# A change to a kernel

A Trainium2 kernel in raw Bass. Each change is traced through the code before it is run; then its result is given, and at the end why.

## The inputs

From the reference program:

~~~python
D_MODEL = 1024
BATCH = 1
SEQ = 256
DEPTH = 2
CHUNK = 64
N_MIXERS = 4
N_A = len(range(0, DEPTH, N_MIXERS))
N_B = len(range(1, DEPTH, N_MIXERS))
N_C = len(range(2, DEPTH, N_MIXERS))
N_D = len(range(3, DEPTH, N_MIXERS))
EPS = 1e-6
Q_BLOCK = 128
MLA_HEADS = 16
MLA_NOPE = 64
MLA_ROPE = 32
MLA_QK = MLA_NOPE + MLA_ROPE
MLA_V = 64
MLA_Q_RANK = 384
MLA_KV_RANK = 256
ROPE_BASE = 10000.0
ML_HEADS = 4
ML_QK = D_MODEL // 8
ML_V = D_MODEL // 4
GATE_CAP = 15.0
GLA_HEADS = 4
GLA_K = D_MODEL // 8
GLA_V = D_MODEL // 4
GLA_GATE_RANK = 16
GLA_TAU = 16.0
CONV_WIDTH = 31
D_FF = 4 * D_MODEL
N_A_LAYERS = DEPTH // 2
N_B_LAYERS = DEPTH - N_A_LAYERS
D_FF_2 = 2816
CONV_WIDTH_2 = 3
N_HEADS = 16
N_KV_GROUPS = 4
HEADS_PER_GROUP = N_HEADS // N_KV_GROUPS
HEAD_DIM = D_MODEL // N_HEADS
N_BRANCH = 3
CMP_BLOCK = 32
CMP_STRIDE = 16
CMP_HIDDEN = 2 * HEAD_DIM
SLC_BLOCK = 64
N_SELECT = 16
WINDOW = 512
N_BUCKETS = 32
MAX_EXACT = N_BUCKETS // 2
MAX_DISTANCE = 4096
NEG = -1e30
def setup_inputs(seed=0):
    out = dict(first_inputs(seed))
    for name, value in second_inputs(seed + 1).items():
        if name != "x":
            out[name + "_2"] = value
    return out
def setup_inputs(seed=0):
    import zlib
    import numpy as np
    out = dict(_drawn_inputs(seed))
    spreads = {}
    factors = {'norm_mix': 2.83,
     'mla_q_norm': 8.0,
     'mla_kv_norm': 8.0,
     'mla_q_gain': 8.0,
     'mla_k_gain': 8.0,
     'mlstm_head_norm': 6.938,
     'ffn1_norm_2': 8.0,
     'mix_norm_2': 3.63,
     'ffn2_norm_2': 21.486,
     'attn_q_norm_2': 27.336,
     'kv_norm_2': 26.603,
     'k_norm_2': 23.448,
     'cmp_pe_k_2': 106.845,
     'cmp_pe_v_2': 199.555,
     'rel_bias_2': 29.062}
    for name, (base, spread) in spreads.items():
        noise = np.random.default_rng([zlib.crc32(name.encode()), seed]).standard_normal(out[name].shape)
        drawn = base * np.exp(spread * noise) if base else spread * noise
        out[name] = __import__('jax').numpy.asarray(drawn.astype(out[name].dtype))
    for name, factor in factors.items():
        out[name] = (out[name] * factor).astype(out[name].dtype)
    return out
~~~

## The kernel

This version passes the check below. Parts that the changes do not touch are left out, as marked.

~~~python
from contextlib import ExitStack
import numpy as np
import concourse.bass as bass
from concourse import mybir
F32 = mybir.dt.float32
F32R = mybir.dt.float32r
ACT = mybir.ActivationFunctionType
ALU = mybir.AluOpType
AX_X = mybir.AxisListType.X
P = 128
S = 256
TB = S // P
D = 1024
KD = D // P
# ... lines 15 to 17 left out
BANK = 512
# ... lines 19 to 21 left out
H, NOPE, ROPE, VD = 16, 64, 32, 64
# ... lines 23 to 25 left out
MH, MQK, MV = 4, 128, 256
GATE_CAP = 15.0
FF1 = 4096 // P
FF2 = 2816 // P
FF2_TILES = -(-FF2 // BLK)
TAPS = 3
G, HG, DH = 4, 4, 64
NC, CSTRIDE, CBLOCK = 15, 16, 32
NC0 = 7
BUCKETS = 32
STAGES = [
    ("dq", 3, 3), ("dkv", 2, 2), ("kr", 1, 1), ("uk", 2, 4), ("uq", 5, 6), ("uv", 2, 4), ("wo_a", 8, 8),
    ("up_0", 32, 32), ("down_0", 32, 8),
    ("mgate", 2, 2), ("mqk", 8, 8), ("mv", 8, 4), ("mo", 8, 4), ("wo_m", 8, 8),
    ("up_1", 32, 32), ("down_1", 32, 8),
    ("glu_0", 44, 44), ("out_0", 24, 8), ("cin", 24, 24), ("cout", 8, 8), ("glu_1", 44, 44), ("out_1", 24, 8),
    ("kv", 8, 4), ("kvc", 4, 4), ("glu_2", 44, 44), ("out_2", 24, 8),
# ... lines 43 to 51 left out
for _name, _n in [("mix_0", 8), ("ffn_0", 8), ("mix_1", 8), ("ffn_1", 8), ("pre_0", 8), ("mid_0", 8), ("post_0", 8),
                  ("kvn", 8), ("pre_1", 8), ("mid_1", 8), ("post_1", 8), ("q_norm", KQ), ("kv_norm", KKV),
# ... lines 54 to 66 left out
def constants():
# ... lines 68 to 71 left out
    put("blockdiag", np.kron(np.eye(2), np.ones((DH, DH))))
    put("causal", np.triu(np.ones((P, P))))
    put("select", np.kron(np.eye(MH), np.ones((1, P))))
# ... lines 75 to 90 left out
    put("groups", np.kron(np.eye(G), np.ones((NC, 1))))
# ... lines 92 to 96 left out
def build(nc, x_in, tiles, vecs, rows, consts, rel_bias, w1c_k, w1c_v, w2c_k, w2c_v, y_out):
    ctx = ExitStack()
    with ctx:
# ... lines 100 to 112 left out
        con = sb("con", [P, N_CONST])
        ones = sb("ones", [P, P])
# ... lines 115 to 128 left out
        with nc.sbuf_tensor("os", [P, KD * 2 * S], F32R) as os_:
            pass
        bias = sb("bias", [P, H * S])
        with nc.sbuf_tensor("w1c_all", [P, 2 * 16 * P], F32) as w1c_all:
            pass
        xs = sb("xs", [P, KD * 2 * S], F32R)
        sb("apart_h", [P, 128])
        with nc.sbuf_tensor("hs", [P, FF1 * 2 * S], F32R) as hs:
# ... lines 137 to 140 left out
        psum = ctx.enter_context(nc.psum_tensor("psum", [P, 8 * BANK], F32))
        def bank(b, a=0, z=BANK, p=slice(None)):
            return psum[p, b * BANK + a:b * BANK + z]
        def const(name, a, z, p=slice(None)):
# ... lines 145 to 153 left out
        vec_loaded, loaded = sem("vec_loaded"), sem("loaded")
# ... lines 155 to 179 left out
            sem(f"c_{n}") for n in ("loaded", "loaded2", "sqd", "sum", "std", "bias", "gelu", "kc", "kcsqd", "kcss", "kcstdd"))
# ... lines 181 to 188 left out
        for name, _, outs in STAGES:
            half0[name], hid0[name], sil0[name] = n_half, n_hid, n_sil
            kind = name.split("_")[0]
            if kind == "up":
                n_half += outs
            n_hid += {"up": outs, "glu": outs // 2, "cin": outs // 3}.get(kind, 0)
            n_sil += {"glu": outs // 2}.get(kind, 0)
# ... lines 196 to 217 left out
        HEAD_SQ = [(k_tok[:, tb * 1024:(tb + 1) * 1024], NOPE, 2 * H + tb * H) for tb in range(TB)] + [(kr_tok, ROPE, 4 * H)]
# ... lines 219 to 268 left out
        c_at = FF2 * 2 * S
# ... lines 270 to 275 left out
        def by_step(ap, odd):
            return ap.rearrange("p (c n o) -> p n c o", n=STEPS, o=2)[:, :, :, odd]
# ... lines 278 to 301 left out
        NORMS = ["mix_0", "cq", "ffn_0", "mix_1", "ffn_1", "pre_0", "mid_0", "post_0", "kvn", "mid_1", "post_1"]
        NEXT = dict(zip(RES, NORMS[2:]))
        TO_ROWS = [n for n in NORMS if n not in ("cq", "mid_1")]
        TO_COLUMNS = ["mix_0", "cq", "mix_1", "kvn", "mid_1"]
# ... lines 306 to 313 left out
        for name in ["mix_0", "cq", "o_a", "ffn_0", "mix_1", "o_m", "ffn_1", "pre_0", "mid_0", "post_0", "kvn", "pre_1", "mid_1",
# ... lines 315 to 317 left out
        SQ0 = {"mix_0": 0, "cq": KD} | {name: KD + 1 + KD * j for j, name in enumerate(RES)}
# ... lines 319 to 321 left out
        SIDE = 384
# ... lines 323 to 358 left out
        def _(pool):
            pool.memset(ones[:, :], 1.0).then_inc(const_ready, 1)
# ... lines 361 to 383 left out
            for j in range(2):
                pool.tensor_copy(qkT[j][QK:QK + TB, :], const("onehot", 0, 2 * S, slice(QK, QK + TB))).then_inc(a_rows, 1)
# ... lines 386 to 423 left out
        def _(act):
# ... lines 425 to 440 left out
            def split_x(dst, src, gain):
                act.activation(dst, src, ACT.Copy, scale=gain).then_inc(xhi_ready, 1)
# ... lines 443 to 445 left out
            def residual_one(name):
                t0, o0, gain = TILE0[name], OUT0[name], VEC[NEXT[name]]
                act.preload_act_table(ACT.Sqrt)
                with act.Fori(0, KD // 4) as i:
                    for u in range(4):
                        xo = at(x, i * (4 * S) + u * S, S)
                        act.wait_ge(out_read, i * 4 + (o0 + u + 1))
                        split_x(at(xs, i * (8 * S) + u * 2 * S, S), xo, at(vec, i * 4 + (gain + u), 1))
                        act.activation(sq[u][:, :], xo, ACT.Square).then_inc(sq_ready, 1)
                        split(t0 + u + RING, i)
            def residual(name, per, outs=KD, between=None):
# ... lines 457 to 460 left out
                def four(i):
                    for u in range(4):
                        for j in range(per):
                            split(t0 + u * per + j + RING, i * per)
                        if not last:
                            act.wait_ge(x_ready, i * 4 + (x0 + u + 1))
                            split_x(at(xs, i * (8 * S) + u * 2 * S, S), at(x, i * (4 * S) + u * S, S), at(vec, i * 4 + (gain + u), 1))
                            act.activation(sq[u][:, :], at(x, i * (4 * S) + u * S, S), ACT.Square).then_inc(sq_ready, 1)
                        if between:
                            between(i * 4 + u)
                if not last:
                    act.preload_act_table(ACT.Sqrt)
                if last or between:
                    for i in range(outs // 4):
                        four(i)
                else:
                    with act.Fori(0, outs // 4) as i:
# ... lines 478 to 489 left out
            def glu(name, between=None):
                t0, o0 = TILE0[name], OUT0[name]
                between = between or {}
                def four(i):
                    for u in range(4):
# ... lines 495 to 501 left out
                        if isinstance(i, int) and i * 4 + u in between:
                            between[i * 4 + u]()
                peeled = max(between, default=-1) // 4 + 1
# ... lines 505 to 507 left out
                with act.Fori(peeled, FF2 // 2) as i:
# ... lines 509 to 519 left out
            def mla():
# ... lines 521 to 523 left out
                root("mix_0")
                used("dq", 3, 1)
                for k in range(KQ + KKV):
                    act.wait_ge(out_read, OUT0["dq"] + k + 1)
                    gain = VEC["q_norm"] + k if k < KQ else VEC["kv_norm"] + k - KQ
                    split_x(hi_part(os_, k), cqf[:, k * S:(k + 1) * S], vec[:, gain:gain + 1])
                    if k >= KQ:
                        split(TILE0["dkv"] + k - KQ + RING)
# ... lines 532 to 536 left out
                def squares(n):
                    src = HEAD_SQ[n][0]
                    if n >= 3:
                        act.wait_ge(head_sum, n - 2)
                    act.activation(mscr[n % 3][:, 0:src.shape[-1]], src, ACT.Square).then_inc(head_sq, 1)
# ... lines 542 to 558 left out
                def turned(i, u):
                    act.wait_ge(a_turn, i * 4 + (u + 1))
                    act.activation(qkT[u % 2][0:QK, :], bank(turn_bank[u % 2], 0, 512, slice(0, QK)), ACT.Copy).then_inc(a_qkT, 1)
# ... lines 562 to 584 left out
            def out_hi(name, chunks=range(KD), gain=None):
                for k in chunks:
                    act.wait_ge(o_turn[name], k + 1)
                    act.activation(hi_part(os_, k), bank(out_bank(name, k), 0, S), ACT.Copy,
                                   scale=1.0 if gain is None else vec[:, gain + k:gain + k + 1]).then_inc(xhi_ready, 1)
            def mlstm():
                root("mix_1")
                used("mgate", 2)
                used("mqk", 2)
# ... lines 594 to 599 left out
                act.activation(m_tf, m_nb, ACT.Ln, bias=ones[0:MH, 0:1]).then_inc(m_tanh, 1)
                used("mqk", 8, 2)
# ... lines 602 to 627 left out
                between = {("mv", 1): [floors, lambda: exps(0)], ("mv", 2): [lambda: exps(1)], ("mv", 3): [lambda: exps(2)],
# ... lines 629 to 632 left out
                for name in ("mv", "mo"):
                    for j in range(8):
# ... lines 635 to 637 left out
                        for step in between.get((name, j), []):
                            step()
                out_hi("o_m", range(4, KD), VEC["head_norm"])
            def nsa_kv():
                root("kvn")
                for k in range(KD):
                    used("kv", k + 1, k)
                    split_x(hi_part(os_, k), x[:, k * S:(k + 1) * S], vec[:, VEC["pre_1"] + k:VEC["pre_1"] + k + 1])
# ... lines 646 to 652 left out
            def other_rows(o):
                act.wait_ge(c_swap, o + 1)
                blk, g = c_blk[o // 2], 2 * (o % 2)
                act.activation(blk[0:DH, :, g + 1], by_step(bank(6 + o % 2, 0, S, slice(0, DH)), 0), ACT.Copy)
                act.activation(blk[DH:P, :, g], by_step(bank(6 + o % 2, 0, S, slice(DH, P)), 1), ACT.Copy).then_inc(c_swapped, 1)
# ... lines 658 to 765 left out
            for k in range(KD):
                act.wait_ge(x_loaded[k // 2], 16)
                split_x(hi_part(xs, k), x[:, k * S:(k + 1) * S], vec[:, VEC["mix_0"] + k:VEC["mix_0"] + k + 1])
# ... lines 769 to 797 left out
            glu("glu_2", {u: lambda u=u: early(u) for u in range(8)} |
# ... lines 799 to 804 left out
            residual("out_2", FF2_TILES, between=bias_rows)
# ... lines 806 to 811 left out
        def _(dve):
# ... lines 813 to 840 left out
            def rest_x(dst, src, gain, hi, count):
                dve.wait_ge(xhi_ready, count)
                dve.scalar_tensor_tensor(out=dst, in0=src, scalar=gain, in1=hi_of(hi), op0=ALU.mult, op1=ALU.subtract).then_inc(xs_ready, 1)
# ... lines 844 to 847 left out
            def plain(name, outs, dst, p=slice(None), lo=False, between=None):
                for o in range(outs):
                    dve.wait_ge(tile_done, TILE0[name] + o + 1)
                    b = 7 if (name, o) == ("dkv", 1) else (OUT0[name] + o) % 4
# ... lines 852 to 854 left out
                    if between and o in between:
                        between[o]()
            def narrow(name, width, out_bank=None):
                b = OUT0[name] % 4
                dve.wait_ge(tile_done, TILE0[name] + 1)
                dve.tensor_copy(fsum[b][0:width, :], bank(out_bank or b, 0, S, slice(0, width))).then_inc(out_read, 1)
            def token_major(name, outs, dst, tiles_, col=0, each=lambda t: None):
                for o in range(outs):
# ... lines 863 to 867 left out
                    src = bank((OUT0[name] + o) % 4)
                    if len(d.shape) == 3:
                        src = src.rearrange("p (n d) -> p n d", d=DH)
                    dve.tensor_scalar(d, src, rstd[:, col + o % 2:col + o % 2 + 1], None, ALU.mult).then_inc(out_read, 1)
                    if o + 1 == outs or tiles_(o + 1) > tiles_(o):
                        take_lo(TILE0[name] + tiles_(o) - 1 + RING)
                        each(tiles_(o) - 1)
            def residual_one(name):
                t0, o0, norm_ = TILE0[name], OUT0[name], NEXT[name]
                if name != "cout":
                    dve.wait_ge(lo_ready, t0 + RING)
                for o in range(KD):
# ... lines 880 to 884 left out
                    rest_x(lo_part(xs, o), xo, vec[:, VEC[norm_] + o:VEC[norm_] + o + 1], hi_part(xs, o), XS0[norm_] + o + 1)
                    dve.wait_ge(sq_ready, SQ0[name] + o + 1)
                    dve.wait_ge(ssq_ready, SSQ0[norm_] + o + 1)
                    dve.tensor_tensor(ssq[:, :], ssq[:, :], sq[o % 4][:, :], ALU.add).then_inc(ssq_ready, 1)
                take_lo(t0 + KD - 1 + RING)
            def residual(name, per):
                t0, o0 = TILE0[name], OUT0[name]
                x0 = KD * SCALED.index(name)
                def four(i):
                    for u in range(4):
# ... lines 895 to 906 left out
                        if name in NEXT:
                            chunk = i * (8 * S) + u * 2 * S
                            norm_ = NEXT[name]
                            rest_x(at(xs, chunk + S, S), xo, at(vec, i * 4 + (VEC[norm_] + u), 1), at(xs, chunk, S),
                                   i * 4 + (XS0[norm_] + u + 1))
                        take_lo(t0 + u * per + per - 1 + RING, i * per)
                        if name in NEXT:
                            dve.wait_ge(sq_ready, i * 4 + (SQ0[name] + u + 1))
                            dve.wait_ge(ssq_ready, i * 4 + (SSQ0[norm_] + u + 1))
# ... lines 916 to 922 left out
            def h_lo(name, src, chunk, count):
                dve.wait_ge(hhi_ready, count)
                dve.tensor_tensor(at(hs, chunk + S, S), src, hi_of(at(hs, chunk, S)), ALU.subtract).then_inc(hs_ready, 1)
# ... lines 926 to 935 left out
            def glu(name, between=None):
                t0, o0, h0 = TILE0[name], OUT0[name], hid0[name]
                between = between or {}
                def four(i):
                    for u in range(4):
# ... lines 941 to 952 left out
                        if isinstance(i, int) and i * 4 + u in between:
                            between[i * 4 + u]()
                peeled = max(between, default=-1) // 4 + 1
                for i in range(peeled):
                    four(i)
                with dve.Fori(peeled, FF2 // 2) as i:
# ... lines 959 to 992 left out
            def out_lo(name, chunks=range(KD), gain=None):
                for k in chunks:
                    dve.wait_ge(xhi_ready, XS0[name] + k + 1)
                    dve.scalar_tensor_tensor(out=lo_part(os_, k), in0=bank(out_bank(name, k), 0, S),
                                             scalar=1.0 if gain is None else vec[:, gain + k:gain + k + 1],
                                             in1=hi_of(hi_part(os_, k)), op0=ALU.mult, op1=ALU.subtract).then_inc(xs_ready, 1)
            def mla():
                plain("dq", 3, lambda o: cqf[:, o * S:(o + 1) * S], lo=True)
                plain("dkv", 2, lambda o: cqf[:, (KQ + o) * S:(KQ + o + 1) * S])
                for k in (3, 4, 0, 1, 2):
                    if k == 0:
                        take_lo(TILE0["dkv"] + RING)
                        narrow("kr", ROPE)
                    g = VEC["q_norm"] + k if k < KQ else VEC["kv_norm"] + k - KQ
                    rest_x(lo_part(os_, k), cqf[:, k * S:(k + 1) * S], vec[:, g:g + 1], hi_part(os_, k), XS0["cq"] + k + 1)
# ... lines 1008 to 1015 left out
                def head_sums(n):
                    src, d, first = HEAD_SQ[n]
                    w = src.shape[-1]
# ... lines 1019 to 1021 left out
                def up_kv(name, dst, g):
                    for tb in range(TB):
# ... lines 1024 to 1027 left out
                        src = bank((OUT0[name] + 2 * g + tb) % 4)
                        if name == "uv":
                            d, src = v3[:, tb * H + 8 * g:tb * H + 8 * g + 8, 0:VD], src.rearrange("p (n c) -> p n c", c=VD)
                        else:
                            d = dst[:, tb * n + g * 512:tb * n + (g + 1) * 512]
                        dve.tensor_scalar(d, src, rstd[:, col:col + 1], None, ALU.mult).then_inc(out_read, 1)
# ... lines 1034 to 1043 left out
                dve.tensor_scalar(bias_row[:, :], bank(6, 0, 2 * S, slice(0, H)), -1.0, None, ALU.mult).then_inc(bias_done, 1)
# ... lines 1045 to 1101 left out
            def mlstm():
# ... lines 1103 to 1105 left out
                for o, (dst, b) in enumerate(((m_ti, "b_i"), (m_tf, "b_f"))):
                    k = OUT0["mgate"] + o
                    dve.wait_ge(tile_done, TILE0["mgate"] + o + 1)
                    dve.tensor_tensor(dst, bank(k % 4, 0, S, slice(0, MH)), rb[0:MH, :], ALU.mult).then_inc(out_read, 1)
# ... lines 1110 to 1122 left out
                plain("mqk", 8, lambda o: m_qk[:, o * S:(o + 1) * S], lo=True, between={4: decays, 5: stabilizers})
# ... lines 1124 to 1187 left out
            def nsa_kv():
                def pre(k):
                    g = VEC["pre_1"] + k
                    rest_x(lo_part(os_, k), x[:, k * S:(k + 1) * S], vec[:, g:g + 1], hi_part(os_, k), XS0["pre_1"] + k + 1)
# ... lines 1192 to 1206 left out
                for o in range(4):
# ... lines 1208 to 1212 left out
                    for e, own in enumerate((g, g + 1)):
                        rows = slice(e * DH, (e + 1) * DH)
# ... lines 1215 to 1228 left out
            def keys_turned():
# ... lines 1230 to 1237 left out
            def compressed():
# ... lines 1239 to 1244 left out
                for e in range(2):
                    rows = slice(e * DH, (e + 1) * DH)
# ... lines 1247 to 1252 left out
                dve.tensor_tensor(vc[0:n, :].rearrange("p (g d) -> p g d", g=G),
                                  bank(7, 0, DH, slice(0, n)).unsqueeze(1).to_broadcast([n, G, DH]),
                                  const("groups", 0, G, slice(0, n)).unsqueeze(2).to_broadcast([n, G, DH]), ALU.mult).then_inc(c_end, 1)
            def nsa():
# ... lines 1257 to 1296 left out
                def compressed_turned(g):
                    src = psum[0:G * NC, 0:4 * BANK].rearrange("p (b c) -> p b c", b=4)[:, :, SIDE:]
                    dve.tensor_copy(n_cpT[0:G * NC, :].rearrange("p (b c) -> p b c", b=4), src).then_inc(n_cTs, 1)
                def compressed_scales(g):
                    dve.wait_ge(n_cexp, 2 * g + 2)
                    mine = slice(8 * g, 8 * g + 8)
# ... lines 1303 to 1309 left out
                def compressed_outputs(g, tb):
                    if g:
                        dve.wait_ge(n_oo, 4)
                    src = psum[:, 0:4 * BANK].rearrange("p (b c) -> p b c", b=4)[:, :, SIDE:].rearrange("p b (e d) -> p b e d", e=2)
                    dve.tensor_tensor(n_oc[:, tb * 512:(tb + 1) * 512].rearrange("p (b e d) -> p b e d", b=4, e=2), src,
# ... lines 1315 to 1383 left out
            for k in range(KD):
                g = VEC["mix_0"] + k
                rest_x(lo_part(xs, k), x[:, k * S:(k + 1) * S], vec[:, g:g + 1], hi_part(xs, k), k + 1)
# ... lines 1387 to 1401 left out
            norm("mix_0")
# ... lines 1403 to 1407 left out
            norm("mix_1")
# ... lines 1409 to 1422 left out
            norm("kvn")
            nsa_kv()
            glu("glu_2", {0: keys, 6: keys_turned, 11: compression_bias, 17: compressed})
            residual("out_2", FF2_TILES)
            norm("mid_1")
            nsa()
            residual_one("wo_n")
            norm("post_1")
            glu("glu_3")
            residual("out_3", FF2_TILES)
        @block.tensor
        def _(pe):
            def odd_matmul(b=7):
                pe.matmul(bank(b, 448, 508), const("blockdiag", 0, P), ones[:, 0:60], start=True, stop=True)
            def narrow_product(out_bank, lhs, k, src, first, last, inside=None):
                s, c = lhs
                x_hi, x_lo = src[:, k * 2 * S:k * 2 * S + S], src[:, k * 2 * S + S:(k + 1) * 2 * S]
                out = bank(out_bank, 0, S)
                pe.matmul(out, w_hi[s][:, c:c + P], x_hi, start=first, stop=False)
                pe.matmul(out, w_hi[s][:, c:c + P], x_lo, start=False, stop=False)
                if inside:
                    inside()
                return pe.matmul(out, w_lo[s][:, c:c + P], x_hi, start=False, stop=last)
            def sums(name):
                if name == "cq":
                    pe.wait_ge(cq_added, 1)
                    for tb in range(TB):
                        for k, col in ((0, 4), (KQ, 6)):
                            ins = pe.matmul(bank(STAT, col + tb, col + tb + 1), ASQ[:, k * S + tb * P:k * S + (tb + 1) * P], ones[:, 0:1],
                                            start=True, stop=True)
                else:
                    pe.wait_ge(ssq_ready, SSQ0[name] + KD + 1)
                    if name == "mix_0":
                        pe.wait_ge(const_ready, 3)
                    if name in TO_ROWS:
                        ins = pe.matmul(bank(RB, 0, S), ones[:, :], ssq[:, :], start=True, stop=True)
                    if name in TO_COLUMNS:
# ... lines 1460 to 1466 stand in the diff
                    side = (name, u) == ("dkv", 1)
                    s, b = (t0 + u) % RING, 7 if side else (o0 + u) % 4
                    pe.wait_ge(lo_ready, i * 4 + (t0 + u + 1))
                    if not side and not (isinstance(i, int) and o0 + u + 4 * i < 4):
                        pe.wait_ge(out_read, i * 4 + (o0 + u - 3))
# ... lines 1472 to 1478 stand in the diff
                    pe.wait_ge(out_read, o0 + 1 - 3)
                    for k in range(KD):
                        pe.wait_ge(xs_ready, XS0[xs_name] + k + 1)
                        if norm_ and k == KD - 1:
                            sums(norm_)
                        for u in range(2):
                            ins = narrow_product((o0 + u) % 4, ((t0 + u) % RING, k * P), k, src, k == 0, k == KD - 1)
                            if k == KD - 1:
                                ins.then_inc(tile_done, 1)
                head = outs if outs < 16 else outs % 8 or 8
                while head <= max(between, default=0):
                    head += 8
                paired = norm_ is not None and outs > 1 and name != "dq"
                if paired:
                    two()
                if odd:
                    odd_matmul()
                for u in range(2 if paired else 0, head):
                    one(u, 0, u == 0)
                    if u in between:
                        between[u]()
                    if norm_ and not paired and u == norm_at:
                        sums(norm_)
                if head < outs:
                    with pe.Fori(0, (outs - head) // 8) as i:
                        for u in range(8):
                            one(head + u, i * 2)
            def residual(name, per, chunks, src, ready):
                t0, o0 = TILE0[name], OUT0[name]
                for o in range(KD):
                    pe.wait_ge(out_read, o0 + o - 3)
                    for j in range(per):
                        t = t0 + o * per + j
                        pe.wait_ge(lo_ready, t + 1)
                        for k in range(min(BLK, chunks - j * BLK)):
                            c = j * BLK + k
                            if o == 0:
                                pe.wait_ge(*ready(c))
                            ins = narrow_product((o0 + o) % 4, (t % RING, k * P), c, src, c == 0, c == chunks - 1)
                        ins.then_inc(tile_done, 1)
            def residual_one(name, src, ready, between=None, odds=True):
                between = between or {}
                t0, o0 = TILE0[name], OUT0[name]
                def chunk(o, c, inside=None):
# ... lines 1523 to 1525 left out
                    ins = narrow_product((o0 + o) % 4, ((t0 + o) % RING, c * P), c, src, c == 0, c == KD - 1, inside)
                    if c == KD - 1:
                        ins.then_inc(tile_done, 1)
                for c in range(KD):
# ... lines 1530 to 1532 left out
                    if c in between:
                        between[c]()
                for o in range(2, KD):
                    for c in range(KD):
                        chunk(o, c, odd_matmul if odds and (o, c) == (2, 0) else None)
                        if odds and o == 2 and c in (2, 4):
                            odd_matmul()
            def token_major(name, groups, chunks, k0=0, xs_name=None, src=xs, norm_=None, between=None):
                t0, o0 = TILE0[name], OUT0[name]
                for n in range(groups * chunks):
                    g, c = divmod(n, chunks)
                    s, col = (t0 + n // 2) % RING, n % 2 * 512
                    pe.wait_ge(lo_ready, t0 + n // 2 + 1)
                    if c == 0:
                        pe.wait_ge(out_read, o0 + 2 * g + 1 - 3)
                    if xs_name and g == 0:
                        pe.wait_ge(xs_ready, XS0[xs_name] + 1 + ((k0 + c + KKV) % (KQ + KKV) if xs_name == "cq" else k0 + c))
                    for tb in range(TB):
                        x_hi, x_lo = (src[:, (k0 + c) * 2 * S + part_ * S + tb * P:][:, 0:P] for part_ in range(2))
                        out = bank((o0 + 2 * g + tb) % 4)
                        pe.matmul(out, x_hi, w_hi[s][:, col:col + 512], start=c == 0, stop=False)
                        pe.matmul(out, x_hi, w_lo[s][:, col:col + 512], start=False, stop=False)
                        ins = pe.matmul(out, x_lo, w_hi[s][:, col:col + 512], start=False, stop=c == chunks - 1)
                    if n % 2 == 1 or n == groups * chunks - 1:
                        ins.then_inc(tile_done, 1)
                    if norm_ and n == chunks // 2:
                        sums(norm_)
                    if between and n in between:
                        between[n]()
            def turn_narrow(name, width):
                pe.wait_ge(out_read, OUT0[name] + 1)
                f = fsum[OUT0[name] % 4][0:width, :]
                for tb in range(TB):
                    ins = pe.transpose(bank(7, tb * width, (tb + 1) * width), f[:, tb * P:(tb + 1) * P], const("ident", 0, width, slice(0, width)))
                return ins
            def turn_outputs(name, src, ready, chunks=range(KD)):
                pe.wait_ge(*ready)
                for k in chunks:
                    if name == "o_n":
                        pe.wait_ge(n_oo, k + 1)
                        if k >= 4:
                            pe.wait_ge(*((n_od, 11 + k) if k < 6 else (xs_ready, XS0[name] + k - 3)))
                    elif name == "o_m" and k >= 3:
                        pe.wait_ge(xs_ready, XS0[name] + k - 2)
                    for tb in range(TB):
                        ins = pe.transpose(bank(out_bank(name, k), tb * P, (tb + 1) * P), src[:, tb * D + k * P:tb * D + (k + 1) * P], ident)
# ... lines 1579 to 1585 stand in the diff
                  .then_inc(row_ready, 1)
                token_major("uk", 2, KKV, KQ, "cq", os_, "cq", {0: lambda: turn_narrow("kr", ROPE).then_inc(a_rope, 1)})
                token_major("uq", 3, KQ, 0, "cq", os_)
                token_major("uv", 2, KKV, KQ, None, os_)
                def turn(i, u):
                    if u % 2 == 0:
                        pe.wait_ge(a_st, i * 2 + (u // 2 + 1))
                    if not (isinstance(i, int) and 4 * i + u < 2):
                        pe.wait_ge(a_qkT, i * 4 + (u - 1))
                    for n, src in enumerate((q_st, k_st)):
                        src = src[u // 2].rearrange("p (t h d) -> p t h d", t=TB, h=2)
                        for tb in range(TB):
                            at_ = (n * TB + tb) * P
                            ins = pe.transpose(bank(turn_bank[u % 2], at_, at_ + P, slice(0, QK)), src[:, tb, u % 2, :], ident)
                    ins.then_inc(a_turn, 1)
                def scores(i, u):
                    pe.wait_ge(a_qkT, i * 4 + (u + 1))
                    if not (isinstance(i, int) and 4 * i + u < 2):
                        pe.wait_ge(a_exp, i * 8 + 2 * (u - 1))
                    qk, b = qkT[u % 2][0:QK + TB, :], score_bank[u % 2]
                    pe.matmul(bank(b, 0, P), qk[:, 0:P], qk[:, S:S + P], start=True, stop=True)
                    pe.matmul(bank(b, P, 3 * P), qk[:, P:S], qk[:, S:2 * S], start=True, stop=True).then_inc(a_s, 1)
                def turn_probs(i, u):
                    pe.wait_ge(a_exp, i * 8 + 2 * (u + 1))
                    if not (isinstance(i, int) and 4 * i + u < 2):
                        pe.wait_ge(a_pTs, i * 4 + (u - 1))
                    for n in range(3):
                        ins = pe.transpose(bank(4 + u % 2, n * P, (n + 1) * P), prob[u % 2][:, n * P:(n + 1) * P], ident)
                    ins.then_inc(a_pT, 1)
                def values(i, u):
                    pe.wait_ge(a_pTs, i * 4 + (u + 1))
                    if not (isinstance(i, int) and 4 * i + u < 2):
                        pe.wait_ge(a_o, i * 4 + (u - 1))
                    b, pT = 6 + u % 2, probT[u % 2]
                    v = [at(v_tok, i * (4 * (VD + 1)) + (tb * H + u) * (VD + 1), VD + 1) for tb in range(TB)]
                    pe.matmul(bank(b, 0, VD + 1), pT[:, 0:P], v[0], start=True, stop=True)
                    pe.matmul(bank(b, P, P + VD + 1), pT[:, P:2 * P], v[0], start=True, stop=False)
                    pe.matmul(bank(b, P, P + VD + 1), pT[:, 2 * P:3 * P], v[1], start=False, stop=True).then_inc(a_pv, 1)
# ... lines 1624 to 1632 left out
                warm(8, 6)
# ... lines 1634 to 1639 left out
                    if done == H - 2:
                        pe.wait_ge(a_exp, 2 * H)
                        turn_outputs("o_a", o_tok, (a_o, 8), range(2, 4))
                    if done == H - 1:
                        pe.wait_ge(a_pTs, H)
                        turn_outputs("o_a", o_tok, (a_o, 12), range(4, 6))
                heads_loop(pe, lambda i, u: ahead(turn, i, u, 3), lambda i, u: ahead(scores, i, u, 2), values,
                           lambda i, u: ahead(turn_probs, i, u, 1), outputs_turned)
            def mlstm():
                def turn_rows():
                    pe.wait_ge(m_rows, 1)
                    for n, src in enumerate((m_a, m_nm)):
                        for tb in range(TB):
                            col = (n * TB + tb) * MH
                            ins = pe.transpose(bank(7, col, col + MH), src[:, tb * P:(tb + 1) * P], con[0:MH, CONST["ident"]:CONST["ident"] + MH])
                    ins.then_inc(m_at, 1)
                def scores(h):
                    if h >= 2:
                        pe.wait_ge(m_logw, h - 1)
                    pe.matmul(bank(4 + h % 2, 0, S), const("select", h * P, (h + 1) * P, slice(0, MH)), m_ng, start=True, stop=True)\
                      .then_inc(m_bcd, 1)
                    if h == 1:
                        pe.wait_ge(m_cols, 1)
                    if h >= 2:
                        pe.wait_ge(m_ptd, h - 1)
                    q, k = (m_qk[:, (n * MH + h) * S:(n * MH + h + 1) * S] for n in range(2))
                    pe.matmul(bank(6 + h % 2, 0, S), k[:, 0:P], q, start=True, stop=True)
                    pe.matmul(bank(6 + h % 2, S, S + P), k[:, P:S], q[:, P:S], start=True, stop=True).then_inc(m_st, 1)
                def numerators(h):
                    if h == 0:
                        pe.wait_ge(m_one_, 1)
                        pe.wait_ge(m_ptd, MH)
                    else:
                        pe.wait_ge(m_hd, max(h - 1, 1))
                    pe.wait_ge(out_read, OUT0["mv"] + (2 if h < 2 else 4))
                    b, w = 4 + 2 * (h % 2), m_w[h]
                    v = [m_v[:, (tb * MH + h) * (MV + 1):(tb * MH + h + 1) * (MV + 1)] for tb in range(TB)]
                    pe.matmul(bank(b, 0, MV + 1), w[:, 0:P], v[0], start=True, stop=True)
# ... lines 1678 to 1684 stand in the diff
                                                  5: lambda: numerators(3), 13: lambda: turn_outputs("o_m", m_h, (m_gated, 1), range(3)),
                                                  14: lambda: turn_outputs("o_m", m_h, (m_gated, 1), [3])})
            def nsa_kv():
                token_major("kv", 2, KD, 0, "kvn", xs, "kvn")
                feature("kvc", 4, "kvn", between={u: lambda u=u: swap_rows(u - 1) for u in range(1, 4)})
            def swap_rows(o):
                pe.wait_ge(c_flat_, o + 1)
                if o >= 2:
                    pe.wait_ge(c_swapped, o - 1)
                pe.matmul(bank(6 + o % 2, 0, S), c_turned_rows, c_flat[o], start=True, stop=True).then_inc(c_swap, 1)
            def keys_turned():
                pe.wait_ge(c_kn, 1)
                pe.wait_ge(c_swapped, 4)
                for b in range(4):
                    for tb in range(TB):
                        ins = pe.transpose(bank(6 + b // 2, b % 2 * S + tb * P, b % 2 * S + (tb + 1) * P),
                                           kn_tok[:, tb * 512 + b * P:tb * 512 + (b + 1) * P], ident)
                ins.then_inc(c_kt, 1)
            def compress():
                pe.wait_ge(c_loaded, 16 * 8)
                pe.wait_ge(out_read, OUT0["kvc"] + 4)
                for j in range(2):
                    for n in range(CBLOCK // 2):
                        w = w1c[j][:, n * P:(n + 1) * P]
                        blk = c_blk[j][:, n % STEPS, :, n // STEPS:n // STEPS + NC]
                        ins = pe.matmul(bank(4, j * P, j * P + (G + 1) * NC), w, blk, start=n == 0, stop=n == CBLOCK // 2 - 1)
                ins.then_inc(c_hd, 1)
            def compressed():
                pe.wait_ge(c_loaded2, 16 * 2)
                pe.wait_ge(c_gelu, 1)
                pe.wait_ge(c_kT, 2)
                pe.matmul(bank(6, 0, G * NC), w2c[0], c_hid[0], start=True, stop=True).then_inc(c_kc, 1)
                pe.wait_ge(c_gelu, 2)
                pe.matmul(bank(7, 0, DH, slice(0, G * NC)), c_hid[1], w2c[1][:, 0:DH], start=True, stop=True).then_inc(c_vcd, 1)
            def compressed_sums():
                pe.wait_ge(c_kcsqd, 1)
                pe.matmul(bank(5, 64, 64 + G * NC), const("blockdiag", 0, P), c_kcsq, start=True, stop=True).then_inc(c_kcss, 1)
            def nsa():
# ... lines 1723 to 1739 left out
                def compressed_turn(g):
                    pe.wait_ge(n_cexp, 2 * g + 2)
                    for tb in range(TB):
                        for j in range(2):
                            cols = (2 * g + j) * G * NC
                            pe.transpose(bank(2 * tb + j, SIDE, BANK, slice(0, G * NC)), n_cl[tb][:, cols:cols + G * NC], ident)
# ... lines 1746 to 1750 left out
                def score(k, e, br, q0, q1, k1, at_):
                    rows = slice(e * DH, (e + 1) * DH)
# ... lines 1753 to 1803 left out
                def gate_product():
                    t = TILE0["ngate"]
                    pe.wait_ge(lo_ready, t + 1)
                    for k in range(KD):
                        ins = narrow_product(6, (t % RING, k * P), k, xs, k == 0, k == KD - 1)
                    ins.then_inc(tile_done, 1)
                token_major("nq", 2, KD, xs_name="mid_1", norm_="mid_1", between={13: lambda: turn_queries(0)})
                pe.wait_ge(c_end, 2)
                pe.wait_ge(n_qTd, 2)
                first_scores(0)
                gate_product()
                pe.wait_ge(out_read, OUT0["nq"] + 4)
                pe.wait_ge(n_log, 1)
                compressed_scores(0)
                first_scores(1)
                turn_narrow("ngate", 3 * H).then_inc(n_gturn, 1)
                for k in range(PAIRS):
                    if k == 0:
                        turn_probs(0, 0)
                    if k == 1:
                        values(0, 0)
                    if k + 1 < PAIRS:
                        scores(k + 1)
                    if k == 2:
                        turn_queries(1)
                        values(1, 0)
                    if k:
                        turn_probs(k, 0)
                    if k > 2:
                        values(k - 1, 0)
                    if k == PAIRS - 1:
                        pe.wait_ge(n_log, H)
                        turn_outputs("o_n", no_tok, (n_oo, 1), range(2))
                    if k == 2:
                        values(1, 1)
                    turn_probs(k, 1)
                    if k not in (0, 2):
                        values(k - 1, 1)
                values(PAIRS - 1, 0)
                values(PAIRS - 1, 1)
                turn_outputs("o_n", no_tok, (n_oo, 1), range(2, 4))
            def turn_others(name, src, ready):
                return {c: lambda c=c: turn_outputs(name, src, ready, [c + 3]) for c in range(KD - 3)}
            def after(event, first):
                return lambda c: (event, first + c + 1)
            def warm(n, b=7):
# ... lines 1850 to 1856 stand in the diff
            residual("down_0", FF1 // BLK, FF1, hs, after(hs_ready, hid0["up_0"]))
            mlstm()
            residual_one("wo_m", os_, after(xs_ready, XS0["o_m"]),
                         {3: lambda: turn_outputs("o_m", m_h, (m_gated, 2), [4, 5, 6]),
                          4: lambda: turn_outputs("o_m", m_h, (m_gated, 2), [7])})
            feature("up_1", FF1, "ffn_1", norm_="ffn_1", odd=True)
            residual("down_1", FF1 // BLK, FF1, hs, after(hs_ready, hid0["up_1"]))
            feature("glu_0", 2 * FF2, "pre_0", norm_="pre_0", odd=True)
            residual("out_0", FF2_TILES, FF2, hs, after(hs_ready, hid0["glu_0"]))
            feature("cin", 3 * KD, "mid_0", norm_="mid_0", odd=True)
            residual_one("cout", hs, after(hs_ready, hid0["cin"]), odds=False)
# ... lines 1868 to 1874 stand in the diff
            feature("glu_3", 2 * FF2, "post_1", norm_="post_1", odd=True)
            residual("out_3", FF2_TILES, FF2, hs, after(hs_ready, hid0["glu_3"]))
def feature_tiles(w):
    k, m = w.shape[0] // P, w.shape[1] // P
    per = -(-k // BLK)
    out = np.zeros((m, P, per * BLK, P), np.float32)
    out[:, :, :k] = w.reshape(k, P, m, P).transpose(2, 1, 0, 3)
    return out.reshape(m, P, per, TILE).transpose(0, 2, 1, 3).reshape(m * per, P, TILE)
def token_tiles(w):
    k, g = w.shape[0] // P, w.shape[1] // 512
    out = np.zeros((-(-k * g // 2) * 2, P, 512), np.float32)
    out[:k * g] = w.reshape(k, P, g, 512).transpose(2, 0, 1, 3).reshape(k * g, P, 512)
    return out.reshape(-1, 2, P, 512).transpose(0, 2, 1, 3).reshape(-1, P, TILE)
def by_rows(w):
    return np.ascontiguousarray(w.reshape(-1, P, w.shape[1]).transpose(1, 0, 2).reshape(P, -1))
def narrow_tile(w):
    out = np.zeros((P, KD, P), np.float32)
    out[:, :, :w.shape[1]] = w.reshape(KD, P, -1).transpose(1, 0, 2)
    return out.reshape(1, P, TILE)
def interleave(*ws):
    k = ws[0].shape[0]
    return np.stack([w.reshape(k, -1, P) for w in ws], axis=2).reshape(k, -1)
_OUT = ((D, S), "float32")
def kernel(**inputs):
    import concourse.bacc as bacc
    from concourse.bass_utils import run_bass_kernel_spmd
    a = {n: np.asarray(v) for n, v in inputs.items()}
    heads = np.array([g * HG + hg for hg in range(HG) for g in range(G)])
    w_ukv = a["mla_w_ukv"][0].reshape(KV_RANK, H, NOPE + VD)
    w_dkv = a["mla_w_dkv"][0]
    m_in, w_if = a["mlstm_w_in"][0], a["mlstm_w_if"][0]
    mqk = 2 * MH * MQK
    kv = a["w_kv_2"].reshape(D, 3, 2, G, DH)
    wq = a["attn_w_q_2"][0]
    glu, out, mlp1, mlp2 = {}, {}, a["ffn_w1"], a["ffn_w2"]
    for n, (which, layer) in enumerate((("ffn1", 0), ("ffn2", 0), ("ffn1", 1), ("ffn2", 1))):
        w = a[f"{which}_w_in_2"][layer]
        glu[n] = feature_tiles(interleave(w[:, :FF2 * P], w[:, FF2 * P:]))
        out[n] = feature_tiles(a[f"{which}_w_out_2"][layer])
    w_cin = a["conv_w_in_2"][0]
    stream = [
# ... lines 1916 to 1919 left out
        narrow_tile(w_if[:, :MH]), narrow_tile(w_if[:, MH:]), feature_tiles(m_in[:, :mqk]),
        token_tiles(m_in[:, mqk:mqk + MH * MV]), token_tiles(m_in[:, mqk + MH * MV:]), feature_tiles(a["mlstm_w_o"][0]),
# ... lines 1922 to 1936 left out
    for name, v in (("mix_0", a["norm_mix"][0]), ("ffn_0", a["norm_ffn"][0]), ("mix_1", a["norm_mix"][1]), ("ffn_1", a["norm_ffn"][1]),
                    ("pre_0", a["ffn1_norm_2"][0]), ("mid_0", a["mix_norm_2"][0]), ("post_0", a["ffn2_norm_2"][0]),
                    ("kvn", a["kv_norm_2"]), ("pre_1", a["ffn1_norm_2"][1]), ("mid_1", a["mix_norm_2"][1]),
# ... lines 1940 to 1958 left out
~~~

## The check

Each version is built for the chip and then run in the instruction-level simulator with its race detector on. The run must end, and the outputs must be finite and agree with the reference within bounds. A version can fail by a data race, a semaphore race, a deadlock, NaN or inf, wrong values, a read of memory that it has not written, or a refusal by the build. The simulator fills memory that was never written with NaN and refuses most reads of bytes that still belong to an earlier tile.

## Change 1, to the kernel above

~~~diff
--- before.py
+++ after.py
@@ -1460,7 +1460,7 @@
                         for tb in range(TB):
                             ins = pe.matmul(bank(STAT, tb, tb + 1), ssq[:, tb * P:(tb + 1) * P], ones[:, 0:1], start=True, stop=True)
                 ins.then_inc(stat_done, 1)
-            def feature(name, outs, xs_name, src=xs, norm_=None, between=None, norm_at=0, odd=False):
+            def feature(name, outs, xs_name, src=xs, norm_=None, between=None, norm_at=0, odd=False, odds_at=()):
                 between = between or {}
                 t0, o0 = TILE0[name], OUT0[name]
                 def one(u, i=0, wait_x=False):
@@ -1472,7 +1472,10 @@
                     for k in range(KD):
                         if wait_x:
                             pe.wait_ge(xs_ready, XS0[xs_name] + k + 1)
-                        ins = narrow_product(b, (s, k * P), k, src, k == 0, k == KD - 1)
+                        inside = odd_matmul if u in odds_at and k == 0 else None
+                        ins = narrow_product(b, (s, k * P), k, src, k == 0, k == KD - 1, inside)
+                        if u in odds_at and k in (2, 4):
+                            odd_matmul()
                     ins.then_inc(tile_done, 1)
                 def two():
                     pe.wait_ge(lo_ready, t0 + 2)
@@ -1579,7 +1582,7 @@
                     ins.then_inc(o_turn[name], 1)
             def mla():
                 feature("dq", 3, "mix_0", norm_="mix_0", norm_at=2)
-                feature("dkv", 2, "mix_0")
+                feature("dkv", 2, "mix_0", odds_at=(0,))
                 feature("kr", 1, "mix_0")
                 pe.wait_ge(loaded, 16 * 3)
                 pe.matmul(bank(6, 0, 2 * S, slice(0, H)), relb[:, :], const("onehot", 0, 2 * S, slice(0, BUCKETS + 1)), start=True, stop=True)\
@@ -1678,7 +1681,7 @@
                     pe.matmul(bank(b + 1, 0, MV + 1), w[:, P:2 * P], v[0], start=True, stop=False)
                     pe.matmul(bank(b + 1, 0, MV + 1), w[:, 2 * P:3 * P], v[1], start=False, stop=True).then_inc(m_num, 1)
                 feature("mgate", 2, "mix_1", norm_="mix_1", odd=True)
-                feature("mqk", 8, "mix_1")
+                feature("mqk", 8, "mix_1", odds_at=(0,))
                 token_major("mv", 2, KD, between={0: turn_rows, 2: lambda: scores(0), 4: lambda: scores(1), 6: lambda: scores(2),
                                                   8: lambda: scores(3)})
                 token_major("mo", 2, KD, between={1: lambda: numerators(0), 2: lambda: numerators(1), 4: lambda: numerators(2),
@@ -1850,7 +1853,12 @@
                 for _ in range(n):
                     pe.matmul(bank(b, 0, P), ones[:, :], ones[:, :], start=True, stop=True)
             pe.wait_ge(const_ready, 1)
-            warm(24)
+            warm(8)
+            for n in range(8):
+                half_ = slice(n % 2 * DH, (n % 2 + 1) * DH)
+                pe.matmul(bank(7, 0, P, half_), ones[:, 0:DH], ones[:, :], start=True, stop=True)
+            for n in range(8):
+                pe.matmul(bank(7, 0, P, slice(0, DH)), ones[:, 0:DH], ones[:, :], start=True, stop=True)
             mla()
             residual_one("wo_a", os_, after(xs_ready, XS0["o_a"]), {0: lambda: turn_outputs("o_a", o_tok, (a_o, H - 1), [6]), 1: lambda: turn_outputs("o_a", o_tok, (a_o, H), [7])})
             feature("up_0", FF1, "ffn_0", norm_="ffn_0", odd=True)
@@ -1868,7 +1876,7 @@
             feature("glu_1", 2 * FF2, "post_0", norm_="post_0", odd=True)
             residual("out_1", FF2_TILES, FF2, hs, after(hs_ready, hid0["glu_1"]))
             nsa_kv()
-            feature("glu_2", 2 * FF2, "pre_1", os_, between={2: lambda: swap_rows(3), 6: keys_turned, 10: compress, 13: compressed, 15: compressed_sums})
+            feature("glu_2", 2 * FF2, "pre_1", os_, odds_at=(0, 3, 7), between={2: lambda: swap_rows(3), 6: keys_turned, 10: compress, 13: compressed, 15: compressed_sums})
             residual("out_2", FF2_TILES, FF2, hs, after(hs_ready, hid0["glu_2"]))
             nsa()
             residual_one("wo_n", os_, after(xs_ready, XS0["o_n"]), {c: lambda c=c: turn_outputs("o_n", no_tok, (n_oo, 1), [c + 4]) for c in range(KD - 4)})
~~~

### Trace

1. The hunks, in order.
 - `feature` gains `odds_at=()`.
 - `one(u)` passes `odd_matmul` as `inside` at k = 0, and calls it again after k = 2 and k = 4, when `u in odds_at`. Each call writes PSUM bank 7, columns 448:508, all partitions, with no wait and no increment.
 - `dkv` gets `odds_at=(0,)`.
 - `mqk` gets `odds_at=(0,)`.
 - The opening `warm(24)` becomes `warm(8)`, then 8 half-width matmuls alternating partitions 0:64 and 64:128 of bank 7, then 8 on 0:64.
 - `glu_2` gets `odds_at=(0, 3, 7)`. Its `between` keeps swap_rows(3) at 2, keys_turned at 6, compress at 10, compressed at 13 and compressed_sums at 15.

2. Operands. `odd_matmul` uses `const("blockdiag", 0, P)` as a 128x128 stationary operand, `ones[:, 0:60]` as the moving one, and an fp32 output of 60 columns inside one bank. `narrow_product` calls `inside()` between its second and third matmuls, which write banks 0 to 3. Does `start=True` on bank 7 disturb the open group? By the Trainium skill's PSUM page, `first_mm` clears bits only in the bank it writes, so a group in banks 0 to 3 survives. The new `u in odds_at` is a plain integer test in the unrolled head. Inside the `Fori`, `one(head + u, i * 2)` has u ≥ head, and no listed index reaches there for these three calls.

3. Opening warm-up. `half_` is 0:64 or 64:128, M = `ones[:, 0:DH]` = 64 columns, K = 128. The output starts at partition 0 or 64, both legal column-tile positions. `pe.wait_ge(const_ready, 1)` follows the memset of `ones`. All groups are start and stop, and nothing printed reads their results. This closes.

4. `dkv`, u = 0. `outs` = 2 and `norm_` is None, so `paired` is False and one(0), one(1) run from the head. one(0) writes bank 7 columns 448:508 three times. one(1) is `side`, so b = 7, and its k = 0 matmul has start=True on columns 0:256. The odd matmuls all precede it on the tensor queue, and the skill states that matmuls start and complete in program order. one(1) has no odd matmul, so no `first_mm` clears bank 7 in the middle of its group. DVE reads bank 7 only after `tile_done` for dkv 1. Is `blockdiag` loaded by then? `sums("mix_0")` waited `const_ready` 3 in `dq` before this; which event makes the third increment is left out, so that point is not settled by a printed line.

5. `mqk`, u = 0. `outs` = 8 and `norm_` is None, so head is 8. The odd matmuls go to bank 7 after `mgate`, which already issues one there. The mLSTM uses of bank 7 come later: `turn_rows` sits in `mv` at n = 0, after all eight `mqk` tiles. The `mgate` outputs use `bank(k % 4)`. No printed reader of bank 7 is open here; the banks of STAT and RB are left out.

6. `glu_2` order. `outs` = 44, so head starts at 44 % 8 = 4 and rises by 8 until it exceeds 15: 12, then 20. `norm_` is None, so `paired` is False. Tiles 0 to 19 run through `one`, each followed by its `between`. The relevant tensor sequence is: kvc one(2), swap_rows(1), kvc one(3), swap_rows(2), one(0) with odds, one(1), one(2), swap_rows(3), one(3) with odds, one(4), one(5), one(6), keys_turned, one(7) with odds.

7. Who else uses bank 7 then? `pe.matmul(bank(6 + o % 2, 0, S), c_turned_rows, c_flat[o], ...).then_inc(c_swap, 1)` writes bank 7 for o = 1 and 3. ScalarE's `other_rows(o)` waits `c_swap` ≥ o + 1, reads `bank(6 + o % 2, 0, S, ...)` in two activations over both partition halves, and raises `c_swapped` to o + 1.

8. At u = 0: is `other_rows(1)` known to be finished? The tensor queue last waited `c_swapped` ≥ 1, in swap_rows(2), which covers only o = 0. one(0) then waits `lo_ready`, `out_read` ≥ o0 - 3 (the first kvc output) and `xs_ready` for `pre_1`. The last follows ScalarE's `split_x` calls in `nsa_kv`, printed before the omitted lines; none of these printed waits names `c_swapped` ≥ 2. That first comes at swap_rows(3), after u = 2. No printed wait orders the odd write of u = 0 behind ScalarE's read of bank 7.

9. At u = 3 the case is tighter. swap_rows(3) waits `c_swapped` ≥ 2, writes bank 7 and raises `c_swap` to 4, which releases `other_rows(3)`. The tensor engine goes straight into one(3). Its waits are `lo_ready` and `out_read` ≥ o0 + 0, the last kvc output already read. After two 256-column matmuls it issues `odd_matmul` into bank 7, and again after k = 2 and k = 4. The next wait that covers `other_rows(3)` is `pe.wait_ge(c_swapped, 4)` in keys_turned, after u = 6. Three odd writes therefore go out after the release of the ScalarE read and before any wait for its end.

10. Does the column split save it? ScalarE reads columns 0:256 and the odd matmul writes 448:508, so no bytes are shared. Both touch bank 7 in all four quadrants. The skill's PSUM page says a TensorE write and a ScalarE read of one bank and quadrant collide even at disjoint columns; the guard must be by bank and quadrant. The suspicion stands as a PSUM bank conflict.

11. At u = 7 there is a byte overlap too. keys_turned with b = 3, tb = 1 writes `bank(7, 384, 512)` and raises `c_kt`. one(7) then overwrites 448:508 with start=True. The DVE's `keys_turned` sits at index 6 of its `glu`, where one index is a pair of tiles, so it would come near tiles 12 and 13; its body is left out. The only tensor wait on `c_kT` is in `compressed`, at u = 13. So the turned keys of tokens 192 to 251 for the last block are replaced by block sums of ones, or the write races the copy.

12. Weighing. Hunks for the warm-up, `dkv` and `mqk` show no printed fault. In `glu_2`, the odd matmuls at u = 0 and especially u = 3 access bank 7 unordered with ScalarE's reads, before the overwrite at u = 7 that would give wrong keys. The forecast is a race by bank conflict as the first failure; wrong values are the alternative if only byte overlap were judged.

Verdict before the run: it fails with a data race (chance of passing: 3 in 100).

### Result

The version failed with a data race.

~~~text
RaceCondition: Single-core race (core 0)
READ(con) without proper synchronization with prior op WRITE(con) that updates loaded to 16, but this READ only waited on loaded >= 0. The prior op is SDMA packets on HWDGE queue of SP (qSPDynamicHW) engines 0,1,2,3,4,5,6,7,8,9,10,11,12,13,14,15 (#9 on engine 0).
Prior Instruction I-61 :  SP DMACopy out=[dt.float32@con_set:[[1542, 128], [1, 1542]]] in=[dt.float32@consts_set:[[1542, 128], [1, 1542]]] queue=qSPDynamicHW mode=Copy oob_is_err=True cce_op=AluOpType.bypass single_packet=False ant_dge_precooked=True  update:S[loaded]+=16
Current Instruction I-6853 :  PE Matmult out=[dt.float32@psum_set+4032:[[4096, 128], [1, 60]]] in=[dt.float32@ones_set:[[128, 128], [1, 60]], dt.float32@con_set+128:[[1542, 128], [1, 128]]] start_tensor_calc=True stop_tensor_calc=True tile_size=(128, 128) tile_position=(0, 0) 
~~~

## Trying a fix

The READ is of `con_set+128`, the `blockdiag` stationary operand of a 60-column matmul at PSUM offset 4032 = 7 * 512 + 448: `odd_matmul`. The WRITE is the DMA of `con` that takes `loaded` to 16. `odds_at=(0,)` on `dkv` makes this PE's first `con` read; `pe.wait_ge(loaded, 16 * 3)` comes only after `kr`, and `const_ready` 3, which step 4 leaned on, does not cover it. The repair needs an operand already present. `ones` is covered by `const_ready` 1, and the product is never read; moving the wait forward would stall PE on three loads. Steps 8, 9 and 11 found a second slip: `glu_2` writes bank 7 beside `other_rows` and over turned keys. Bank 5 has no printed use there before `compressed_sums`, so its odd matmuls belong there.

~~~diff
--- before.py
+++ after.py
@@ -1434,5 +1434,5 @@
         def _(pe):
             def odd_matmul(b=7):
-                pe.matmul(bank(b, 448, 508), const("blockdiag", 0, P), ones[:, 0:60], start=True, stop=True)
+                pe.matmul(bank(b, 448, 508), ones[:, :], ones[:, 0:60], start=True, stop=True)
             def narrow_product(out_bank, lhs, k, src, first, last, inside=None):
                 s, c = lhs
@@ -1461,5 +1461,5 @@
                             ins = pe.matmul(bank(STAT, tb, tb + 1), ssq[:, tb * P:(tb + 1) * P], ones[:, 0:1], start=True, stop=True)
                 ins.then_inc(stat_done, 1)
-            def feature(name, outs, xs_name, src=xs, norm_=None, between=None, norm_at=0, odd=False, odds_at=()):
+            def feature(name, outs, xs_name, src=xs, norm_=None, between=None, norm_at=0, odd=False, odds_at=(), odds_bank=7):
                 between = between or {}
                 t0, o0 = TILE0[name], OUT0[name]
@@ -1473,8 +1473,8 @@
                         if wait_x:
                             pe.wait_ge(xs_ready, XS0[xs_name] + k + 1)
-                        inside = odd_matmul if u in odds_at and k == 0 else None
+                        inside = (lambda: odd_matmul(odds_bank)) if u in odds_at and k == 0 else None
                         ins = narrow_product(b, (s, k * P), k, src, k == 0, k == KD - 1, inside)
                         if u in odds_at and k in (2, 4):
-                            odd_matmul()
+                            odd_matmul(odds_bank)
                     ins.then_inc(tile_done, 1)
                 def two():
@@ -1877,5 +1877,5 @@
             residual("out_1", FF2_TILES, FF2, hs, after(hs_ready, hid0["glu_1"]))
             nsa_kv()
-            feature("glu_2", 2 * FF2, "pre_1", os_, odds_at=(0, 3, 7), between={2: lambda: swap_rows(3), 6: keys_turned, 10: compress, 13: compressed, 15: compressed_sums})
+            feature("glu_2", 2 * FF2, "pre_1", os_, odds_at=(0, 3, 7), odds_bank=5, between={2: lambda: swap_rows(3), 6: keys_turned, 10: compress, 13: compressed, 15: compressed_sums})
             residual("out_2", FF2_TILES, FF2, hs, after(hs_ready, hid0["glu_2"]))
             nsa()
~~~

`odd_matmul` no longer reads `con`, and `ones` is ready before every call. In `glu_2` the odd matmuls leave bank 7 to the swaps and turned keys. No wait or count changes, so no deadlock is added. The open risk is bank 5: STAT or RB may be there, but the reads for `kvn` likely precede the first `kvc` output, whose `out_read` PE awaits at u = 0. Left-out readers of bank 5 remain possible, though unlikely. Chance of passing: 86 in 100.

The patched version passed the check.

The run confirms that the patched version passes; it was not run on a chip. The patch cures the fault and adds no order, but gives up `blockdiag` in all odd matmuls; moving `pe.wait_ge(loaded, 16 * 3)` before `dkv` would keep it. The move to `odds_bank=5` was not tested alone, and it rests on left-out lines: where STAT and RB lie, and whether a left-out line uses bank 5 there, is not printed. "the product is never read" holds for printed lines only. "which step 4 leaned on" is false: step 4 left it unsettled.

## Why change 1 failed

A tensor read of `con` needs a wait ahead of it in the tensor queue that covers the load, such as one on `loaded`, or on an event that another engine raises after waiting for that load. The printed one, `pe.wait_ge(loaded, 16 * 3)`, stands after `feature("kr", ...)`. Before the change it preceded the first printed tensor read of `con`, by the `row_ready` matmul.

On a chip the matmul could read `con` before the DMA lands. The result at columns 448:508 of bank 7 has no printed reader, and the dkv group written afterwards starts with start=True, so printed lines show no harm to an output; whether a left-out line reads those columns is unclear.

The trace in hindsight. The class came out right by a wrong cause: step 12 rested on bank 7 in `glu_2`. Step 4 asked the right question, "Is `blockdiag` loaded by then?", but looked only at `const_ready` and missed the printed wait on `loaded`. Step 12's "the warm-up, `dkv` and `mqk` show no printed fault" is false: `dkv` has it. Steps 8 to 11 describe a possible second fault that the failing run did not reach. The patched version moves those matmuls to `odds_bank=5`, which fits them, but no run shows that they failed in bank 7. Step 11 rested on a left-out body, and its "one index is a pair of tiles" is false: `four` takes four indices and runs `FF2 // 2` = 11 times, which makes 44 indices, one for each tile of `glu_2`. Index 6 is therefore tile 6, so the write at u = 7 would race the copy instead of surely coming before it.

To carry over. When a filler matmul is put earlier in the tensor queue, check each SBUF operand, constants included, for a wait that covers its load or last write, directly or through another engine, and that stands before the new place, as well as the output's bank.
